# A change to a kernel

A Trainium2 kernel in raw Bass. Each change is traced through the code before it is run; then its result is given, and at the end why.

## The inputs

From the reference program:

~~~python
D_MODEL = 1024
BATCH = 1
SEQ = 1024
DEPTH = 1
MEM_LEN = 256
EPS = 1e-6
CONV_WIDTH = 3
A_WIDTH = D_MODEL // 2
HEAD_DIM = 64
ATTN_WIDTH = D_MODEL // 2
N_Q_HEADS = ATTN_WIDTH // HEAD_DIM
N_KV_HEADS = N_Q_HEADS // 4
KV_WIDTH = N_KV_HEADS * HEAD_DIM
WINDOW = 128
BLOCK = 128
ROPE_THETA = 500000.0
ROT_DIM = HEAD_DIM // 4
MEM_HEADS = 4
MEM_HEAD_DIM = D_MODEL // 8
MEM_WIDTH = MEM_HEADS * MEM_HEAD_DIM
N_BRANCHES = 3
IN_SIZES = (A_WIDTH, A_WIDTH, A_WIDTH, A_WIDTH,
            ATTN_WIDTH, KV_WIDTH, KV_WIDTH, ATTN_WIDTH,
            MEM_WIDTH, MEM_WIDTH,
            N_BRANCHES * D_MODEL)
IN_WIDTH = sum(IN_SIZES)
kernel_name = "hybrid_gated_conv_swa_memxattn_block"
_drawn_inputs = setup_inputs
def setup_inputs(seed: int = 0) -> dict:
    key = jax.random.key(seed)
    ks = jax.random.split(key, 14)
    f32 = jnp.float32
    nrm = lambda k, shape, fan_in: jax.random.normal(k, shape, f32) * (fan_in ** -0.5)
    gain = lambda k, shape: 1.0 + 0.05 * jax.random.normal(k, shape, f32)
    return {
        "x": jax.random.normal(ks[0], (BATCH, SEQ, D_MODEL), f32),
        "mem": jax.random.normal(ks[1], (BATCH, MEM_LEN, D_MODEL), f32),
        "g_pre": gain(ks[2], (DEPTH, D_MODEL)),
        "w_in": nrm(ks[3], (DEPTH, D_MODEL, IN_WIDTH), D_MODEL),
        "w_conv": nrm(ks[4], (DEPTH, CONV_WIDTH, A_WIDTH), CONV_WIDTH),
        "attn_sink": 0.5 * jax.random.normal(ks[5], (DEPTH, N_Q_HEADS), f32),
        "g_mem": gain(ks[6], (DEPTH, D_MODEL)),
        "w_mem_kv": nrm(ks[7], (DEPTH, D_MODEL, 2 * MEM_WIDTH), D_MODEL),
        "w_up_a": nrm(ks[8], (DEPTH, A_WIDTH, D_MODEL), A_WIDTH),
        "w_up_b": nrm(ks[9], (DEPTH, ATTN_WIDTH, D_MODEL), ATTN_WIDTH),
        "w_up_m": nrm(ks[10], (DEPTH, MEM_WIDTH, D_MODEL), MEM_WIDTH),
        "w_out": nrm(ks[11], (DEPTH, D_MODEL, D_MODEL), D_MODEL),
        "g_post": gain(ks[12], (DEPTH, D_MODEL)),
    }
def setup_inputs(seed=0):
    import zlib
    import numpy as np
    out = dict(_drawn_inputs(seed))
    spreads = {}
    factors = {'attn_sink': 64.0, 'g_mem': 8.0, 'w_up_b': 5.012}
    for name, (base, spread) in spreads.items():
        noise = np.random.default_rng([zlib.crc32(name.encode()), seed]).standard_normal(out[name].shape)
        drawn = base * np.exp(spread * noise) if base else spread * noise
        out[name] = __import__('jax').numpy.asarray(drawn.astype(out[name].dtype))
    for name, factor in factors.items():
        out[name] = (out[name] * factor).astype(out[name].dtype)
    return out
~~~

## The kernel

This version passes the check below. Parts that the changes do not touch are left out, as marked.

~~~python
from contextlib import ExitStack, contextmanager
import numpy as np
import concourse.bass as bass
from concourse import mybir
P = 128
D = 1024
SEQ = 1024
KC = D // P
NB = SEQ // P
HALF = 512
AW = D // 2
AC = AW // P
HEAD = 64
GROUP = 4
HEADS = 8
MEM = 256
MHEADS = 4
WIN = 3 * P
EPS = 1e-6
ROPE_THETA = 500000.0
ROT = HEAD // 4
F32 = mybir.dt.float32
F32R = mybir.dt.float32r
ALU = mybir.AluOpType
ACT = mybir.ActivationFunctionType
AX = mybir.AxisListType
T_QKV = 0
T_CONV = T_QKV + 2 + AC
T_MA = T_CONV + 4 * AC
T_ZB = T_MA + 2 * KC
T_MQ = T_ZB + AC
T_MEM = T_MQ + AC
T_MB = T_MEM + 2 * MHEADS
T_ZM = T_MB + 2 * KC
T_MM = T_ZM + AC
T_OUT = T_MM + 2 * KC
# ... lines 37 to 42 left out
def await_count(eng, sem, count):
    if not (isinstance(count, int) and count == 0):
        eng.wait_ge(sem, count)
class Chain:
    def __init__(self, eng, sem):
        self.eng, self.sem, self.base, self.inside, self.turn = eng, sem, 0, 0, None
    def link(self, ins):
        self.inside += 1
        ins.then_inc(self.sem, 1)
        at = self.base + self.inside
        if self.turn is not None:
            i, first, per = self.turn
            at = (i - first) * per + at if first else i * per + at
        self.eng.wait_ge(self.sem, at)
    @contextmanager
    def loop(self, first, end, per):
        self.base, self.inside = self.base + self.inside, 0
        with self.eng.Fori(first, end) as i:
            self.turn = (i, first, per)
            yield i
        assert self.inside == per, (self.inside, per)
        self.base, self.inside, self.turn = self.base + per * (end - first), 0, None
def hybrid_layer(nc, x, mem, w8, wup, wmem, wout, g_pre, g_mem, g_post, w_conv, sink,
                 cos, sin, mask, ident_in, out):
    ctx = ExitStack()
    with ctx:
        def sb(name, shape, dt=F32):
            return ctx.enter_context(nc.sbuf_tensor(name, shape, dt))
        def psum(name, shape):
            return ctx.enter_context(nc.psum_tensor(name, shape, F32))
        def sem(name):
            return ctx.enter_context(nc.semaphore(name))
# ... lines 75 to 79 left out
        raw = sb("raw", [P, 2, D])
        w_hi = sb("w_hi", [P, 2, D], F32R)
        w_lo = sb("w_lo", [P, 2, D], F32R)
        with nc.sbuf_tensor("area_a", [P, AREA_A], F32) as area_a:
# ... lines 84 to 91 left out
        st = sb("st", [P, 12, 8])
# ... lines 93 to 108 left out
        rot_t = area_m[:, ROT0:ROT0 + SEQ]
        vT = area_m[:, VT0:VT0 + SEQ]
        mkT = area_a[:, MK0:MK0 + MHEADS * MEM].rearrange("p (h m) -> p h m", h=MHEADS)
        mv = area_a[:, MV0:MV0 + 2 * AW].rearrange("p (b d) -> p b d", b=2)
        memx = area_a[:, MX0:MX0 + 2 * D].rearrange("p (b d) -> p b d", b=2)
        mn_hi = area_r[:, MNH0:MNH0 + KC * MEM].rearrange("p (k m) -> p k m", k=KC)
        mn_lo = area_r[:, MNL0:MNL0 + KC * MEM].rearrange("p (k m) -> p k m", k=KC)
        mprobs = area_a[:, MP0:MP0 + MHEADS * MEM].rearrange("p (h m) -> p h m", h=MHEADS)
        mprobsT = area_a[:, MPT0:MPT0 + 2 * MHEADS * P].rearrange("p (b h q) -> p b h q", b=2, h=MHEADS)
        mqz = area_a[:, MQZ0:MQZ0 + MHEADS * P].rearrange("p (h q) -> p h q", h=MHEADS)
        wout_raw = area_a[:, 0:KC * D]
        gpostb = area_a[:, GP0:GP0 + D]
        tout = area_a[:, TO0:TO0 + 2 * D].rearrange("p (b d) -> p b d", b=2)
        wo_hi = h_hi[:, :, :].rearrange("p k s -> p (k s)")
        wo_lo = h_lo[:, :, :].rearrange("p k s -> p (k s)")
        mb_hi = w_hi[:, :, :].rearrange("p b d -> p (b d)")
        mb_lo = w_lo[:, :, :].rearrange("p b d -> p (b d)")
        pm = psum("pm", [P, 2, SEQ])
        sa = psum("sa", [P, 3, HALF])
        pv = psum("pv", [P, HALF])
        x_landed = [sem(f"x_landed{b}") for b in range(NB)]
        ident_landed = sem("ident_landed")
        small_landed = sem("small_landed")
        st_cleared = sem("st_cleared")
        rope_landed = sem("rope_landed")
# ... lines 134 to 138 left out
        stored = [sem(f"stored{p}") for p in range(2)]
# ... lines 140 to 143 left out
        tile_done = sem("tile_done")
        up_half_done = sem("up_half_done")
        drained = [sem(f"drained{p}") for p in range(2)]
        swapped, roped = sem("swapped"), sem("roped")
        v_turned, v_made = sem("v_turned"), sem("v_made")
        sig_made, y_made, y_hi_made, y_ready = sem("sig_made"), sem("y_made"), sem("y_hi_made"), sem("y_ready")
        q_staged, v_staged = sem("q_staged"), sem("v_staged")
        scored, masked, nm_ready, exped = sem("scored"), sem("masked"), sem("nm_ready"), sem("exped")
        p_ready, turned, pt_act, pt_dve = sem("p_ready"), sem("turned"), sem("pt_act"), sem("pt_dve")
        pv_done, o_taken = sem("pv_done"), sem("o_taken")
        memx_ready, mem_turned, mn_made = sem("memx_ready"), sem("mem_turned"), sem("mn_made")
        mq_staged, mscored, mnm_ready, mexped = sem("mq_staged"), sem("mscored"), sem("mnm_ready"), sem("mexped")
        mp_ready, mturned, merged_done = sem("mp_ready"), sem("mturned"), sem("merged_done")
        wo_hi_made, wo_lo_made = sem("wo_hi_made"), sem("wo_lo_made")
        mb_hi_made, mb_lo_made = sem("mb_hi_made"), sem("mb_lo_made")
        sq_made, out_var, out_root, out_ready = sem("sq_made"), sem("out_var"), sem("out_root"), sem("out_ready")
        act_chain, dve_chain = sem("act_chain"), sem("dve_chain")
        block = ctx.enter_context(nc.Block())
        @block.sync
        def _(sp):
            for b in range(NB):
                sp.dma_start(area_m[:, b * D:(b + 1) * D], x[b * P:(b + 1) * P, :]).then_inc(x_landed[b], 16)
                if b == 1:
                    sp.dma_start(ident[:, :], ident_in).then_inc(ident_landed, 16)
                    sp.dma_start(gpre[:, :], g_pre).then_inc(ident_landed, 16)
                if b == 5:
                    sp.dma_start(raw[:, 0, :], w8[0]).then_inc(raw_landed[0], 16)
            sp.dma_start(raw[:, 1, :], w8[1]).then_inc(raw_landed[1], 16)
            for dst, src in ((gmem[:, :], g_mem), (wconv[:, :, :], w_conv), (sinkb[:, :], sink), (maskb[:, :], mask)):
                sp.dma_start(dst, src).then_inc(small_landed, 16)
# ... lines 174 to 176 left out
            with sp.Fori(1, T_MA // 2) as i:
                for p in range(2):
                    sp.wait_ge(lo_made, 2 * i + (p - 1))
                    sp.dma_start(raw[:, p, :], w8[2 * i + p]).then_inc(raw_landed[p], 16)
            def merge_loads(sp, i, t0, w8_0, up0):
                sp.wait_ge(lo_made, 2 * i + (t0 - 1))
                sp.dma_start(raw[:, 0, :], w8[i + w8_0]).then_inc(raw_landed[0], 16)
                sp.wait_ge(lo_made, 2 * i + t0)
                sp.dma_start(raw[:, 1, 0:AW], wup[i + up0]).then_inc(raw_landed[1], 16)
            with sp.Fori(0, KC) as i:
                merge_loads(sp, i, T_MA, T_MA, 0)
            n8 = T_MA + KC
            with sp.Fori(0, AC) as i:
                for p in range(2):
                    sp.wait_ge(lo_made, 2 * i + (T_ZB + p - 1))
                    sp.dma_start(raw[:, p, :], w8[2 * i + (n8 + p)]).then_inc(raw_landed[p], 16)
            n8 += 2 * AC
            sp.wait_ge(pv_done, 2 * NB)
            for b in range(2):
                sp.dma_start(memx[:, b, :], mem[b * P:(b + 1) * P, :]).then_inc(mem_landed, 16)
            with sp.Fori(0, MHEADS) as i:
                for p in range(2):
                    sp.wait_ge(lo_made, 2 * i + (T_MEM + p - 1))
                    sp.dma_start(raw[:, p, :], wmem[2 * i + p]).then_inc(raw_landed[p], 16)
            with sp.Fori(0, KC) as i:
                merge_loads(sp, i, T_MB, n8, KC)
            n8 += KC
            with sp.Fori(0, AC // 2) as i:
                for p in range(2):
                    sp.wait_ge(lo_made, 2 * i + (T_ZM + p - 1))
                    sp.dma_start(raw[:, p, :], w8[2 * i + (n8 + p)]).then_inc(raw_landed[p], 16)
            n8 += AC
            with sp.Fori(0, KC) as i:
                merge_loads(sp, i, T_MM, n8, 2 * KC)
            sp.wait_ge(y_ready, 3 * AC)
            for n in range(2):
                sp.dma_start(wout_raw[:, n * KC * HALF:(n + 1) * KC * HALF], wout[n]).then_inc(wout_landed[n], 16)
            sp.dma_start(gpostb, g_post).then_inc(gpost_landed, 16)
            sp.wait_ge(lo_made, T_OUT)
            for p in range(2):
                sp.dma_start(raw[:, p, :], x[p * P:(p + 1) * P, :]).then_inc(xres_landed[p], 16)
            with sp.Fori(0, NB // 2 - 1) as i:
                for p in range(2):
                    sp.wait_ge(out_ready, 2 * i + (p + 1))
                    sp.dma_start(out[bass.ds((2 * i + p) * P, P), :], tout[:, p, :]).then_inc(stored[p], 16)
                    sp.dma_start(raw[:, p, :], x[bass.ds((2 * i + (p + 2)) * P, P), :]).then_inc(xres_landed[p], 16)
            for b in range(NB - 2, NB):
                sp.wait_ge(out_ready, b + 1)
                sp.dma_start(out[b * P:(b + 1) * P, :], tout[:, b % 2, :]).then_inc(stored[b % 2], 16)
            for p in range(2):
                sp.wait_ge(stored[p], 16 * (NB // 2))
        @block.gpsimd
        def _(pool):
            def low_part(p, nth, width=D):
                pool.wait_ge(hi_made, nth)
                nc.gpsimd.tensor_tensor(w_lo[:, p, 0:width], raw[:, p, 0:width], w_hi[:, p, 0:width].bitcast(F32),
                                        ALU.subtract).then_inc(lo_made, 1)
            low_part(0, 1)
            pool.wait_ge(x_turned, 8)
            nc.gpsimd.memset(q_swap, 0.0).then_inc(rope_landed, 16)
            low_part(1, 2)
            for t0, end, width in ((2, T_MA, D), (T_MA, T_ZB, AW), (T_ZB, T_MEM, D),
                                   (T_MB + 2, T_ZM, AW), (T_ZM, T_MM, D), (T_MM, T_OUT, AW)):
                if t0 == T_MB + 2:
                    pool.wait_ge(lo_made, t0)
                with pool.Fori(t0 // 2, end // 2) as i:
                    low_part(0, 2 * i + 1)
                    low_part(1, 2 * i + 2, width)
        @block.tensor
        def _(pe):
            def product(t_half, p, chunks, src_hi, src_lo, nth, first=0, last=None, ready=None):
                last = 2 * chunks if last is None else last
                if first == 0:
                    await_count(pe, drained[p], t_half)
                for step in range(first, last):
                    half, k = divmod(step, chunks)
# ... lines 253 to 262 left out
                    if step == 2 * chunks - 1:
                        mm.then_inc(tile_done, 1)
                    elif k == chunks - 1 and chunks == AC:
                        mm.then_inc(up_half_done, 1)
            def from_h(i, t0, q=0, first=0, last=None, ready=None):
                product((t0 + q) // 2 + i, q % 2, KC, h_hi, h_lo, 2 * i + (t0 + q + 1),
                        first, last, ready)
            def from_y(i, t0, first=0, last=None):
                product(t0 // 2 + i, 1, AC, y_hi, y_lo, 2 * i + (t0 + 2), first, last)
            spare = [sa[:, 0, :], sa[:, 1, :], sa[:, 2, :], pv[:, :]]
            def turn_x(n):
                half, k = divmod(n, KC)
                if k == 0:
                    pe.wait_ge(xs_made, 2 * half + 2)
                if n >= 4:
                    pe.wait_ge(h_made, n - 3)
                for b in range(4):
                    src = area_m[:, (4 * half + b) * D + k * P:(4 * half + b) * D + (k + 1) * P]
                    mm = pe.transpose(spare[n % 4][:, b * P:(b + 1) * P], src, ident[:, :])
                mm.then_inc(x_turned, 1)
            def turn_then_wait(step):
                if step % KC == 0:
                    for n in range(step, step + 4):
                        turn_x(n)
                elif step % KC <= 4:
                    turn_x(step + 3)
                pe.wait_ge(h_made, step + 1)
# ... lines 290 to 300 left out
            def conv_tile(j, q):
                product(2 * j + (T_CONV + q) // 2, q % 2, KC, h_hi, h_lo, 4 * j + (T_CONV + q + 1))
# ... lines 303 to 305 left out
            def scores(i, g, window):
                if g == 0:
                    pe.wait_ge(q_staged, i + 1)
                for h in range(GROUP):
                    b = h % 2
                    if h < 2:
                        await_count(pe, pt_dve, 2 * i + g)
                        await_count(pe, pt_act, 4 * i + 2 * g)
                        pe.wait_ge(v_made, 2)
                    else:
                        pe.wait_ge(masked, 8 * i + (4 * g + h - 1))
                    pe.matmul(sa[:, b, 0:WIN], qz[:, g, h, :], window, start=True, stop=True).then_inc(scored, 1)
            def turn_probs(i, g):
                pe.wait_ge(p_ready, 2 * i + (g + 1))
                for j, bank in enumerate((2, 0, 1)):
                    for h in range(GROUP):
                        mm = pe.transpose(sa[:, bank, h * P:(h + 1) * P], probs[:, h, j * P:(j + 1) * P], ident[:, :])
                    mm.then_inc(turned, 1)
            def values(i, g):
                if g == 0:
                    pe.wait_ge(v_staged, i + 1)
                    await_count(pe, o_taken, i)
                for j in range(3):
                    if j == 1:
                        pe.wait_ge(pt_dve, 2 * i + (g + 1))
                    else:
                        pe.wait_ge(pt_act, 4 * i + (2 * g + 1 + j // 2))
                    mm = pe.matmul(pv[:, :], vwin[:, j, g, :], probsT[:, j, :, :].rearrange("p h q -> p (h q)"),
                                   start=(g == 0 and j == 0), stop=(g == 1 and j == 2))
                mm.then_inc(pv_done, 1)
# ... lines 336 to 375 left out
            for n in range(MHEADS):
# ... lines 377 to 379 left out
                for which, (w, m) in enumerate(parts):
                    if which == 2:
                        pe.wait_ge(lo_made, t + 1)
                    for k in range(KC):
                        mm = pe.matmul(pm[:, p, 0:MEM], w[:, p, k * P:(k + 1) * P], m[:, k, :],
                                       start=(which == 0 and k == 0), stop=(which == 2 and k == KC - 1))
                mm.then_inc(tile_done, 1)
            pe.wait_ge(drained[1], (T_MEM + MHEADS) // 2)
            for n in range(MHEADS):
                p, t = n % 2, T_MEM + MHEADS + n
                pe.wait_ge(hi_made, t + 1)
                for which, (w, m) in enumerate(parts):
                    if which == 2:
                        pe.wait_ge(lo_made, t + 1)
                    for kk in range(2):
                        for b in range(2):
# ... lines 396 to 399 left out
                            if n < MHEADS - 1 and which == 0 and kk == 0 and b == 0:
                                mm.then_inc(drained[p], 1)
                mm.then_inc(tile_done, 1)
            with pe.Fori(0, KC) as i:
                from_h(i, T_MB, 0, 0, 3)
                pe.wait_ge(mq_staged, i + 1)
                pe.wait_ge(drained[1], (T_MEM + 8) // 2)
                for b in range(2):
                    pe.wait_ge(*((pt_act, i + 4 * NB), (pt_dve, i + 2 * NB))[b])
                    for h in range(2 * b, 2 * b + 2):
                        mm = pe.matmul(sa[:, b, (h % 2) * MEM:(h % 2 + 1) * MEM], mqz[:, h, :], mkT[:, h, :],
                                       start=True, stop=True)
                    mm.then_inc(mscored, 1)
                from_h(i, T_MB, 0, 3)
                pe.wait_ge(mp_ready, i + 1)
                for b in range(2):
                    for h in range(MHEADS):
                        mm = pe.transpose(sa[:, b, h * P:(h + 1) * P], mprobs[:, h, b * P:(b + 1) * P], ident[:, :])
                    mm.then_inc(mturned, 1)
                pe.wait_ge(y_ready, 2 * AC)
                from_y(i, T_MB, 0, 6)
# ... lines 421 to 423 left out
                for h in range(MHEADS):
                    for b in range(2):
                        mm = pe.matmul(pv[:, h * P:(h + 1) * P], mv[:, b, h * P:(h + 1) * P], mprobsT[:, b, h, :],
                                       start=(b == 0), stop=(b == 1))
                mm.then_inc(pv_done, 1)
                from_y(i, T_MB, 6)
            with pe.Fori(0, AC // 2) as i:
                for q in range(2):
                    from_h(i, T_ZM, q)
            with pe.Fori(0, KC) as i:
                from_h(i, T_MM)
                pe.wait_ge(y_ready, 3 * AC)
                from_y(i, T_MM)
            def out_block(i, p, first=False):
                b_no = 2 * i + p
                pe.wait_ge(drained[p], T_OUT // 2 + i)
                pe.wait_ge(mb_hi_made, b_no + 2)
                pe.wait_ge(mb_lo_made, b_no + 2)
                for half in range(2):
                    for k in range(KC):
                        if first:
                            pe.wait_ge(wo_lo_made, half * KC + k + 1)
                        n = half * KC + k
                        hi = mb_hi[:, (p * KC + k) * P:(p * KC + k + 1) * P]
                        lo = mb_lo[:, (p * KC + k) * P:(p * KC + k + 1) * P]
                        dst = pm[:, p, half * HALF:(half + 1) * HALF]
                        pe.matmul(dst, hi, wo_hi[:, n * HALF:(n + 1) * HALF], start=(k == 0), stop=False)
                        pe.matmul(dst, lo, wo_hi[:, n * HALF:(n + 1) * HALF], start=False, stop=False)
                        mm = pe.matmul(dst, hi, wo_lo[:, n * HALF:(n + 1) * HALF], start=False, stop=(k == KC - 1))
                mm.then_inc(tile_done, 1)
            out_block(0, 0, first=True)
            out_block(0, 1)
            with pe.Fori(1, NB // 2) as i:
                for p in range(2):
                    out_block(i, p)
        @block.scalar
        def _(act):
            def split_next(p, t_half, nth):
                act.wait_ge(raw_landed[p], 16 * t_half + 16)
                nc.scalar.activation(w_hi[:, p, :], raw[:, p, :], ACT.Copy).then_inc(hi_made, 1)
            def after_tile(t0, per, i, p):
                act.wait_ge(tile_done, per * i + (t0 + 1))
                split_next(p, (per // 2) * i + (t0 + 2) // 2, per * i + (t0 + 3))
            act.wait_ge(st_cleared, 1)
            nc.scalar.activation(st[:, 11, 0:1], st[:, 10, 0:1], ACT.Sqrt)
            def high_of_h(n):
                half, k = divmod(n, KC)
                bank = [sa[:, 0, :], sa[:, 1, :], sa[:, 2, :], pv[:, :]][n % 4]
                act.wait_ge(x_turned, n + 1)
                nc.scalar.activation(h_hi[:, k, half * HALF:(half + 1) * HALF], bank, ACT.Identity,
                                     scale=gpre[:, k:k + 1]).then_inc(h_hi_made, 1)
            def square_sum(b):
                act.wait_ge(x_landed[b], 16)
                nc.scalar.activation(area_a[:, b * D:(b + 1) * D], area_m[:, b * D:(b + 1) * D],
                                     ACT.Square, accum_out=st[:, 0, b:b + 1]).then_inc(ssq_act, 1)
            def roots(pair):
                cols = slice(2 * pair, 2 * pair + 2)
                act.wait_ge(var_made, pair + 1)
                nc.scalar.activation(st[:, 2, cols], st[:, 1, cols], ACT.Sqrt).then_inc(root_made, 1)
            for b in range(5):
                square_sum(b)
# ... lines 485 to 502 left out
            for q in range(2 + AC):
                p = q % 2
                act.wait_ge(tile_done, q + 1)
                if q == 1:
                    nc.scalar.copy(vT, pm[:, 1, :]).then_inc(drained[1], 1)
                else:
                    n = q if q == 0 else q - 1
# ... lines 510 to 527 left out
            def conv_tiles(j):
                act.wait_ge(tile_done, 4 * j + (T_CONV + 1))
                act.wait_ge(drained[1], 2 * j + T_CONV // 2)
                nc.scalar.copy(conv_c, pm[:, 0, :]).then_inc(drained[0], 1)
                split_next(0, 2 * j + (T_CONV + 2) // 2, 4 * j + (T_CONV + 3))
                after_tile(T_CONV + 1, 4, j, 1)
                after_tile(T_CONV + 2, 4, j, 0)
            def conv_z(j):
                act.wait_ge(tile_done, 4 * j + (T_CONV + 4))
                act.wait_ge(drained[1], 2 * j + (T_CONV // 2 + 1))
                nc.scalar.activation(sig, pm[:, 1, :], ACT.Sigmoid).then_inc(sig_made, 1)
                split_next(1, 2 * j + (T_CONV + 5) // 2, 4 * j + (T_CONV + 6))
                act.wait_ge(y_made, j + 1)
                nc.scalar.activation(y_hi[:, j, :], sig, ACT.Copy).then_inc(y_hi_made, 1)
# ... lines 542 to 544 left out
            def exps(i, g):
                act.wait_ge(nm_ready, 2 * i + (g + 1))
                nc.scalar.activation(st[:, 4, 4:8], st[:, 4, 0:4], ACT.Exp)
                for h in range(GROUP):
                    ins = nc.scalar.activation(probs[:, h, :], probs[:, h, :], ACT.Exp,
                                               bias=st[:, 3, h:h + 1], accum_out=st[:, 5, h:h + 1])
                ins.then_inc(exped, 1)
            def take_probs(i, g):
                await_count(act, pv_done, 2 * i + g)
                for n, (j, bank) in enumerate(((0, 2), (2, 1))):
                    act.wait_ge(turned, 6 * i + (3 * g + j + 1))
                    nc.scalar.copy(probsT[:, j, :, :],
                                   sa[:, bank, :].rearrange("p (h q) -> p h q", h=GROUP)).then_inc(pt_act, 1)
            def merge_a(i):
                take_probs(i, 0)
                exps(i, 1)
                act.wait_ge(tile_done, 2 * i + (T_MA + 1))
                act.wait_ge(drained[1], i + T_MA // 2)
                nc.scalar.activation(sig, pm[:, 0, :], ACT.Sigmoid).then_inc(drained[0], 1)
                split_next(0, i + (T_MA + 2) // 2, 2 * i + (T_MA + 3))
                take_probs(i, 1)
                act.wait_ge(tile_done, 2 * i + (T_MA + 2))
                split_next(1, i + (T_MA + 2) // 2, 2 * i + (T_MA + 4))
# ... lines 568 to 575 left out
            def gated(i, q, t0, n0):
                p = q
                act.wait_ge(tile_done, 2 * i + (t0 + q + 1))
                act.wait_ge(y_ready, 2 * i + (n0 + q))
                nc.scalar.activation(sig, pm[:, p, :], ACT.Sigmoid).then_inc(sig_made, 1)
                split_next(p, i + (t0 + q + 2) // 2, 2 * i + (t0 + q + 3))
                act.wait_ge(y_made, 2 * i + (n0 + q + 1))
                nc.scalar.activation(y_hi[:, 2 * i + q, :], sig, ACT.Copy).then_inc(y_hi_made, 1)
# ... lines 584 to 591 left out
            for n in range(2 * MHEADS):
                p, t = n % 2, T_MEM + n
                act.wait_ge(tile_done, t + 1)
                if n < MHEADS:
                    nc.scalar.copy(mkT[:, n, :], pm[:, p, 0:MEM]).then_inc(drained[p], 1)
                elif n == 2 * MHEADS - 1:
                    nc.scalar.copy(mv, pm[:, 1, :].rearrange("p (b d) -> p b d", b=2)).then_inc(drained[1], 1)
                split_next(p, (t + 2) // 2, t + 3)
            act.wait_ge(y_ready, 2 * AC)
            with act.Fori(0, KC) as i:
# ... lines 602 to 606 left out
                ins.then_inc(mexped, 1)
                act.wait_ge(tile_done, 2 * i + (T_MB + 1))
                nc.scalar.activation(sig, pm[:, 0, :], ACT.Sigmoid).then_inc(drained[0], 1)
                split_next(0, i + (T_MB + 2) // 2, 2 * i + (T_MB + 3))
                act.wait_ge(mturned, 2 * i + 1)
                act.wait_ge(pv_done, i + 2 * NB)
                nc.scalar.copy(mprobsT[:, 0, :, :],
                               sa[:, 0, :].rearrange("p (h q) -> p h q", h=MHEADS)).then_inc(pt_act, 1)
                act.wait_ge(tile_done, 2 * i + (T_MB + 2))
                split_next(1, i + (T_MB + 2) // 2, 2 * i + (T_MB + 4))
            act.wait_ge(merged_done, KC)
            with act.Fori(0, AC // 2) as i:
                for q in range(2):
                    gated(i, q, T_ZM, 2 * AC)
            def gate_m(i, more):
                act.wait_ge(tile_done, 2 * i + (T_MM + 1))
                act.wait_ge(merged_done, i + KC)
                nc.scalar.activation(sig, pm[:, 0, :], ACT.Sigmoid).then_inc(drained[0], 1)
                if more:
                    split_next(0, i + (T_MM + 2) // 2, 2 * i + (T_MM + 3))
                    act.wait_ge(tile_done, 2 * i + (T_MM + 2))
                    split_next(1, i + (T_MM + 2) // 2, 2 * i + (T_MM + 4))
            act.wait_ge(y_ready, 3 * AC)
# ... lines 630 to 632 left out
            def wout_high(steps):
                for n in steps:
                    act.wait_ge(wout_landed[n // KC], 16)
                    nc.scalar.activation(wo_hi[:, n * HALF:(n + 1) * HALF], wout_raw[:, n * HALF:(n + 1) * HALF],
                                         ACT.Copy).then_inc(wo_hi_made, 1)
            def merged_high(p, at, k0=0, k1=KC):
                dst = mb_hi[:, (p * KC + k0) * P:(p * KC + k1) * P].rearrange("p (k q) -> p k q", k=k1 - k0)
                nc.scalar.activation(dst, merged[:, k0:k1, at], ACT.Copy).then_inc(mb_hi_made, 1)
            merged_high(0, slice(0, P), 0, KC - 1)
            wout_high(range(2))
            act.wait_ge(merged_done, 2 * KC)
            merged_high(0, slice(0, P), KC - 1)
            wout_high(range(2, 2 * KC))
            act.wait_ge(tile_done, T_OUT)
            merged_high(1, slice(P, 2 * P))
            def out_block(i, p, more):
                act.wait_ge(tile_done, 2 * i + (T_OUT + p + 1))
                await_count(act, stored[p], 16 * i)
                nc.scalar.activation(tout[:, p, :], pm[:, p, :], ACT.Square,
                                     accum_out=st[:, 6, p:p + 1]).then_inc(sq_made, 1)
                if more:
                    merged_high(p, bass.ds((2 * i + (p + 2)) * P, P))
                act.wait_ge(out_var, 2 * i + (p + 1))
                nc.scalar.activation(st[:, 8, p:p + 1], st[:, 7, p:p + 1], ACT.Sqrt).then_inc(out_root, 1)
            for p in range(2):
                out_block(0, p, True)
            with act.Fori(1, NB // 2 - 1) as i:
                for p in range(2):
                    out_block(i, p, True)
            for p in range(2):
                out_block(NB // 2 - 1, p, False)
        @block.vector
        def _(dve):
            chain = Chain(dve, dve_chain)
            link = chain.link
            def inv_root(var, root, r, t):
                link(nc.vector.reciprocal(r, root))
                link(nc.vector.tensor_tensor(t, r, r, ALU.mult))
                link(nc.vector.tensor_tensor(t, t, var, ALU.mult))
                link(nc.vector.tensor_scalar(t, t, -0.5, 1.5, ALU.mult, ALU.add))
                link(nc.vector.tensor_tensor(r, r, t, ALU.mult))
            nc.vector.memset(st[:, :, :], 0.0).then_inc(st_cleared, 1)
            dve.wait_ge(st_cleared, 1)
            def scale_pair(pair):
                cols = slice(2 * pair, 2 * pair + 2)
                dve.wait_ge(ssq_act, 2 * pair + 2)
                nc.vector.tensor_scalar(st[:, 1, cols], st[:, 0, cols], 1.0 / D, EPS, ALU.mult,
                                        ALU.add).then_inc(var_made, 1)
                dve.wait_ge(var_made, pair + 1)
                dve.wait_ge(root_made, pair + 1)
                inv_root(st[:, 1, cols], st[:, 2, cols], st[:, 9, cols], st[:, 10, cols])
                for b in range(2 * pair, 2 * pair + 2):
                    ins = nc.vector.tensor_scalar(area_m[:, b * D:(b + 1) * D], area_m[:, b * D:(b + 1) * D],
                                                  st[:, 9, b:b + 1], None, ALU.mult)
                ins.then_inc(xs_made, 1)
# ... lines 688 to 703 left out
            for n in range(1 + AC):
                dst = kT if n == 0 else qT[:, n - 1, :]
                dve.wait_ge(drained[0 if n == 0 else (n + 1) % 2], 1 if n == 0 else (n + 1) // 2 + 1)
                link(nc.vector.tensor_tensor(dst, q_raw, cosb, ALU.mult))
                dve.wait_ge(swapped, 64 * (n + 1))
                link(nc.vector.tensor_tensor(rot_t, q_swap, sinb, ALU.mult))
                nc.vector.tensor_tensor(dst, dst, rot_t, ALU.add).then_inc(roped, 1)
            dve.wait_ge(small_landed, 64)
            nc.vector.memset(conv_cu[:, 0:1], 0.0)
            link(nc.vector.memset(conv_cu[:, SEQ + 1:SEQ + 2], 0.0))
            def tap_weight(j, tap):
                return wconv[:, tap, j:j + 1] if isinstance(j, int) else wconv[:, tap, bass.ds(j, 1)]
            def conv_tiles(j):
                dve.wait_ge(tile_done, 4 * j + (T_CONV + 2))
                dve.wait_ge(drained[0], 2 * j + (T_CONV // 2 + 1))
                nc.vector.tensor_tensor(conv_cu[:, 1:SEQ + 1], pm[:, 1, :], conv_c, ALU.mult).then_inc(drained[1], 1)
                dve.wait_ge(drained[1], 2 * j + (T_CONV // 2 + 1))
                link(nc.vector.tensor_scalar(conv_t, conv_cu[:, 0:SEQ], tap_weight(j, 0), None, ALU.mult))
                for tap in (1, 2):
                    link(nc.vector.scalar_tensor_tensor(out=conv_t, in0=conv_cu[:, tap:tap + SEQ],
                                                        scalar=tap_weight(j, tap), in1=conv_t,
                                                        op0=ALU.mult, op1=ALU.add))
                dve.wait_ge(tile_done, 4 * j + (T_CONV + 3))
                nc.vector.tensor_tensor(conv_t, pm[:, 0, :], conv_t, ALU.mult).then_inc(drained[0], 1)
            def conv_z(j):
                dve.wait_ge(sig_made, j + 1)
                dve.wait_ge(drained[0], 2 * j + (T_CONV // 2 + 2))
                nc.vector.tensor_tensor(sig, pm[:, 1, :], sig, ALU.mult).then_inc(drained[1], 1)
                dve.wait_ge(drained[1], 2 * j + (T_CONV // 2 + 2))
                nc.vector.tensor_tensor(sig, conv_t, sig, ALU.mult).then_inc(y_made, 1)
                dve.wait_ge(y_hi_made, j + 1)
                nc.vector.tensor_tensor(y_lo[:, j, :], sig, y_hi[:, j, :].bitcast(F32),
                                        ALU.subtract).then_inc(y_ready, 1)
                dve.wait_ge(y_ready, j + 1)
# ... lines 738 to 744 left out
            def stage_q(at):
                link(nc.vector.tensor_copy(qz[0:HEAD, 0, :, :], qT[0:HEAD, :, at]))
                nc.vector.tensor_copy(qz[HEAD:P, 1, :, :], qT[HEAD:P, :, at]).then_inc(q_staged, 1)
# ... lines 748 to 760 left out
            def softmax_tail(i, g):
                dve.wait_ge(exped, 2 * i + (g + 1))
                link(nc.vector.tensor_tensor(st[:, 5, 4:8], st[:, 5, 0:4], st[:, 4, 4:8], ALU.add))
                link(nc.vector.reciprocal(st[:, 6, 0:4], st[:, 5, 4:8]))
                for h in range(GROUP):
                    ins = nc.vector.tensor_scalar(probs[:, h, :], probs[:, h, :], st[:, 6, h:h + 1], None, ALU.mult)
                ins.then_inc(p_ready, 1)
            def take_probs(i, g):
                dve.wait_ge(turned, 6 * i + (3 * g + 2))
                await_count(dve, pv_done, 2 * i + g)
                nc.vector.tensor_copy(probsT[:, 1, :, :],
                                      sa[:, 0, :].rearrange("p (h q) -> p h q", h=GROUP)).then_inc(pt_dve, 1)
            def take_output(i, at):
                dve.wait_ge(pv_done, 2 * i + 2)
                nc.vector.tensor_copy(qT[:, :, at], pv[:, :].rearrange("p (c q) -> p c q", c=AC)).then_inc(o_taken, 1)
            def merge_a(i, window, mask_at, before, after):
                if before is not None:
                    take_output(i - 1, before)
                link(nc.vector.tensor_copy(vwin[:, :, 0, 0:HEAD], vtok[:, window, 0:HEAD]))
                nc.vector.tensor_copy(vwin[:, :, 1, HEAD:P], vtok[:, window, HEAD:P]).then_inc(v_staged, 1)
                softmax_tail(i, 0)
                take_probs(i, 0)
                softmax_head(i, 1, mask_at)
                softmax_tail(i, 1)
                if after is not None:
                    stage_q(after)
                take_probs(i, 1)
            def gate_up_a(i):
                dve.wait_ge(tile_done, 2 * i + (T_MA + 2))
                dve.wait_ge(drained[0], i + (T_MA // 2 + 1))
                at = i if isinstance(i, int) else bass.ds(i, 1)
                nc.vector.tensor_tensor(merged[:, at, :], sig, pm[:, 1, :], ALU.mult).then_inc(drained[1], 1)
            LINKS_A = 10
# ... lines 794 to 809 left out
            def gated(i, q, t0, n0):
                p = q
                dve.wait_ge(sig_made, 2 * i + (n0 + q + 1))
                nc.vector.tensor_tensor(sig, pm[:, p, :], sig, ALU.mult).then_inc(drained[p], 1)
                dve.wait_ge(drained[p], i + ((t0 + q) // 2 + 1))
                at = bass.ds(2 * i + q, 1)
                nc.vector.tensor_tensor(sig, qT[:, at, :], sig, ALU.mult).then_inc(y_made, 1)
                dve.wait_ge(y_hi_made, 2 * i + (n0 + q + 1))
                nc.vector.tensor_tensor(y_lo[:, at, :], sig, y_hi[:, at, :].bitcast(F32),
                                        ALU.subtract).then_inc(y_ready, 1)
                dve.wait_ge(y_ready, 2 * i + (n0 + q + 1))
# ... lines 821 to 835 left out
            def take_mq(q):
                dve.wait_ge(tile_done, T_MQ + q + 1)
                nc.vector.tensor_copy(qT[:, q, :], pm[:, q % 2, :]).then_inc(drained[q % 2], 1)
# ... lines 839 to 850 left out
            def memory_low(n):
                width = AW if n == T_MB + 1 - T_MEM else D
                dve.wait_ge(lo_made, T_MEM + n)
                dve.wait_ge(hi_made, T_MEM + n + 1)
                nc.vector.tensor_tensor(w_lo[:, n % 2, 0:width], raw[:, n % 2, 0:width],
                                        w_hi[:, n % 2, 0:width].bitcast(F32), ALU.subtract).then_inc(lo_made, 1)
# ... lines 857 to 864 left out
            def stage_mq(at):
                nc.vector.tensor_copy(mqz, qT[:, :, at]).then_inc(mq_staged, 1)
            def merge_in(i, t0, n0):
                dve.wait_ge(tile_done, 2 * i + (t0 + 2))
                dve.wait_ge(drained[0], i + (t0 // 2 + 1))
                nc.vector.tensor_tensor(sig, sig, pm[:, 1, :], ALU.mult).then_inc(drained[1], 1)
                dve.wait_ge(drained[1], i + (t0 // 2 + 1))
                at = i if isinstance(i, int) else bass.ds(i, 1)
                nc.vector.tensor_tensor(merged[:, at, :], merged[:, at, :], sig, ALU.add).then_inc(merged_done, 1)
# ... lines 874 to 894 left out
            LINKS_B = 3
# ... lines 896 to 907 left out
            def wout_low(steps):
                for n in steps:
                    dve.wait_ge(wo_hi_made, n + 1)
                    nc.vector.tensor_tensor(wo_lo[:, n * HALF:(n + 1) * HALF], wout_raw[:, n * HALF:(n + 1) * HALF],
                                            wo_hi[:, n * HALF:(n + 1) * HALF].bitcast(F32),
                                            ALU.subtract).then_inc(wo_lo_made, 1)
            def merged_low(p, at, nth, k0=0, k1=KC):
                cols = slice((p * KC + k0) * P, (p * KC + k1) * P)
                dve.wait_ge(mb_hi_made, nth)
                nc.vector.tensor_tensor(mb_lo[:, cols].rearrange("p (k q) -> p k q", k=k1 - k0), merged[:, k0:k1, at],
                                        mb_hi[:, cols].bitcast(F32).rearrange("p (k q) -> p k q", k=k1 - k0),
                                        ALU.subtract).then_inc(mb_lo_made, 1)
            def last_merge(half):
                cols = slice(half * HALF, (half + 1) * HALF)
                if half == 0:
                    dve.wait_ge(up_half_done, 3 * KC)
                    link(nc.vector.tensor_tensor(sig[:, cols], sig[:, cols], pm[:, 1, cols], ALU.mult))
                else:
                    dve.wait_ge(tile_done, T_OUT)
                    nc.vector.tensor_tensor(sig[:, cols], sig[:, cols], pm[:, 1, cols], ALU.mult).then_inc(drained[1], 1)
                    dve.wait_ge(drained[1], T_OUT // 2)
                nc.vector.tensor_tensor(merged[:, KC - 1, cols], merged[:, KC - 1, cols], sig[:, cols],
                                        ALU.add).then_inc(merged_done, 1)
            dve.wait_ge(drained[0], T_OUT // 2)
            merged_low(0, slice(0, P), 1, 0, KC - 1)
            last_merge(0)
            wout_low(range(1))
            merged_low(0, slice(0, P), 2, KC - 1)
            wout_low(range(1, KC))
            last_merge(1)
            wout_low(range(KC, 2 * KC))
            merged_low(1, slice(P, 2 * P), 3)
            dve.wait_ge(gpost_landed, 16)
            def out_block(i, p, more):
                dve.wait_ge(sq_made, 2 * i + (p + 1))
                var, root, r, t = (st[:, n, p:p + 1] for n in (7, 8, 9, 10))
                nc.vector.tensor_scalar(var, st[:, 6, p:p + 1], 1.0 / D, EPS, ALU.mult, ALU.add).then_inc(out_var, 1)
                dve.wait_ge(out_var, 2 * i + (p + 1))
                if more:
                    merged_low(p, bass.ds((2 * i + (p + 2)) * P, P), 2 * i + (p + 4))
                dve.wait_ge(out_root, 2 * i + (p + 1))
                inv_root(var, root, r, t)
                nc.vector.scalar_tensor_tensor(out=tout[:, p, :], in0=pm[:, p, :], scalar=r, in1=gpostb,
                                               op0=ALU.mult, op1=ALU.mult).then_inc(drained[p], 1)
                dve.wait_ge(drained[p], i + (T_OUT // 2 + 1))
                dve.wait_ge(xres_landed[p], 16 * i + 16)
                nc.vector.tensor_tensor(tout[:, p, :], tout[:, p, :], raw[:, p, :], ALU.add).then_inc(out_ready, 1)
            with chain.loop(0, NB // 2 - 1, 10) as i:
                for p in range(2):
                    out_block(i, p, True)
            for p in range(2):
                out_block(NB // 2 - 1, p, False)
def _units(np_, w, order):
    rows = w.shape[0]
    u = w.reshape(rows // P, P, w.shape[1] // P, P)[:, :, order, :]
    return np_.ascontiguousarray(u.transpose(2, 1, 0, 3)).reshape(len(order), P, rows)
def _tables():
    half = ROT // 2
    inv = np.power(np.float64(ROPE_THETA), -np.arange(half) * (2.0 / ROT)).astype(np.float32)
    ang = (np.arange(SEQ, dtype=np.float32)[None, :] * inv[:, None]).astype(np.float64)
    cos, sin = np.ones((P, SEQ), np.float32), np.zeros((P, SEQ), np.float32)
    for row in (0, HEAD):
        cos[row:row + half] = cos[row + half:row + ROT] = np.cos(ang)
        sin[row:row + half], sin[row + half:row + ROT] = -np.sin(ang), np.sin(ang)
# ... lines 972 to 976 left out
    return cos, sin, strip, np.eye(P, dtype=np.float32)
def kernel(x, mem, g_pre, w_in, w_conv, attn_sink, g_mem, w_mem_kv, w_up_a, w_up_b, w_up_m, w_out, g_post):
# ... lines 979 to 985 left out
    cols = [np.arange(b_k, b_k + P), np.arange(b_v, b_v + P), b_q + pair]
# ... lines 987 to 1000 left out
    def columns(g):
        return np.ascontiguousarray(np.asarray(g)[0].reshape(-1, P).T)
# ... lines 1003 to 1011 left out
    ins = [nc.dram_tensor(f"in_{n}", a.shape, F32, kind="ExternalInput").ap() for n, a in arrays.items()]
    out = nc.dram_tensor("out_0", (SEQ, D), F32, kind="ExternalOutput").ap()
# ... lines 1014 to 1017 left out
~~~

## The check

Each version is built for the chip and then run in the instruction-level simulator with its race detector on. The run must end, and the outputs must be finite and agree with the reference within bounds. A version can fail by a data race, a semaphore race, a deadlock, NaN or inf, wrong values, a read of memory that it has not written, or a refusal by the build. The simulator fills memory that was never written with NaN and refuses most reads of bytes that still belong to an earlier tile. The race detector takes semaphore waits and drains, with what follows from them, as order. Queue order serves between TensorE's matmuls and transposes, except in the row-tile case below; on another engine it does not order a compute instruction's write after an earlier compute instruction's read, whatever the distance. It also counts as data races, when nothing orders them, two engines on one PSUM bank and 32-partition quadrant, reads included; two matmuls from different row tiles of one tiling mode into one bank and quadrant; and two Pool instructions in which different Q7 cores both read or both write the same 16 partitions, the cores being counted from each operand's start partition. A wait on an engine's compute instruction covers its earlier compute instructions. Most reads of SBUF or PSUM bytes last written under another tensor's name are refused, padding included.

## Change 1, to the kernel above

~~~diff
--- before.py
+++ after.py
@@ -118,6 +118,7 @@
         mqz = area_a[:, MQZ0:MQZ0 + MHEADS * P].rearrange("p (h q) -> p h q", h=MHEADS)
         wout_raw = area_a[:, 0:KC * D]
         gpostb = area_a[:, GP0:GP0 + D]
+        squares = area_a[:, 0:2 * D].rearrange("p (b d) -> p b d", b=2)
         tout = area_a[:, TO0:TO0 + 2 * D].rearrange("p (b d) -> p b d", b=2)
         wo_hi = h_hi[:, :, :].rearrange("p k s -> p (k s)")
         wo_lo = h_lo[:, :, :].rearrange("p k s -> p (k s)")
@@ -156,6 +157,7 @@
         mp_ready, mturned, merged_done = sem("mp_ready"), sem("mturned"), sem("merged_done")
         wo_hi_made, wo_lo_made = sem("wo_hi_made"), sem("wo_lo_made")
         mb_hi_made, mb_lo_made = sem("mb_hi_made"), sem("mb_lo_made")
+        out_half_done = sem("out_half_done")
         sq_made, out_var, out_root, out_ready = sem("sq_made"), sem("out_var"), sem("out_root"), sem("out_ready")
         act_chain, dve_chain = sem("act_chain"), sem("dve_chain")
         block = ctx.enter_context(nc.Block())
@@ -220,11 +222,14 @@
                     sp.wait_ge(out_ready, 2 * i + (p + 1))
                     sp.dma_start(out[bass.ds((2 * i + p) * P, P), :], tout[:, p, :]).then_inc(stored[p], 16)
                     sp.dma_start(raw[:, p, :], x[bass.ds((2 * i + (p + 2)) * P, P), :]).then_inc(xres_landed[p], 16)
-            for b in range(NB - 2, NB):
-                sp.wait_ge(out_ready, b + 1)
-                sp.dma_start(out[b * P:(b + 1) * P, :], tout[:, b % 2, :]).then_inc(stored[b % 2], 16)
-            for p in range(2):
-                sp.wait_ge(stored[p], 16 * (NB // 2))
+            sp.wait_ge(out_ready, NB - 1)
+            sp.dma_start(out[SEQ - 2 * P:SEQ - P, :], tout[:, 0, :]).then_inc(stored[0], 16)
+            for half in range(2):
+                sp.wait_ge(out_ready, NB + half)
+                cols = slice(half * HALF, (half + 1) * HALF)
+                sp.dma_start(out[SEQ - P:SEQ, cols], tout[:, 1, cols]).then_inc(stored[1], 16)
+            sp.wait_ge(stored[0], 16 * (NB // 2))
+            sp.wait_ge(stored[1], 16 * (NB // 2 + 1))
         @block.gpsimd
         def _(pool):
             def low_part(p, nth, width=D):
@@ -434,7 +439,7 @@
                 from_h(i, T_MM)
                 pe.wait_ge(y_ready, 3 * AC)
                 from_y(i, T_MM)
-            def out_block(i, p, first=False):
+            def out_block(i, p, first=False, last=False):
                 b_no = 2 * i + p
                 pe.wait_ge(drained[p], T_OUT // 2 + i)
                 pe.wait_ge(mb_hi_made, b_no + 2)
@@ -450,12 +455,16 @@
                         pe.matmul(dst, hi, wo_hi[:, n * HALF:(n + 1) * HALF], start=(k == 0), stop=False)
                         pe.matmul(dst, lo, wo_hi[:, n * HALF:(n + 1) * HALF], start=False, stop=False)
                         mm = pe.matmul(dst, hi, wo_lo[:, n * HALF:(n + 1) * HALF], start=False, stop=(k == KC - 1))
+                    if half == 0 and last:
+                        mm.then_inc(out_half_done, 1)
                 mm.then_inc(tile_done, 1)
             out_block(0, 0, first=True)
             out_block(0, 1)
-            with pe.Fori(1, NB // 2) as i:
+            with pe.Fori(1, NB // 2 - 1) as i:
                 for p in range(2):
                     out_block(i, p)
+            out_block(NB // 2 - 1, 0)
+            out_block(NB // 2 - 1, 1, last=True)
         @block.scalar
         def _(act):
             def split_next(p, t_half, nth):
@@ -645,11 +654,18 @@
             wout_high(range(2, 2 * KC))
             act.wait_ge(tile_done, T_OUT)
             merged_high(1, slice(P, 2 * P))
-            def out_block(i, p, more):
-                act.wait_ge(tile_done, 2 * i + (T_OUT + p + 1))
-                await_count(act, stored[p], 16 * i)
-                nc.scalar.activation(tout[:, p, :], pm[:, p, :], ACT.Square,
-                                     accum_out=st[:, 6, p:p + 1]).then_inc(sq_made, 1)
+            def out_block(i, p, more, last=False):
+                if last:
+                    act.wait_ge(out_half_done, 1)
+                    nc.scalar.activation(squares[:, p, 0:HALF], pm[:, p, 0:HALF], ACT.Square,
+                                         accum_out=st[:, 6, 2:3]).then_inc(sq_made, 1)
+                    act.wait_ge(tile_done, T_OUT + NB)
+                    nc.scalar.activation(squares[:, p, HALF:D], pm[:, p, HALF:D], ACT.Square,
+                                         accum_out=st[:, 6, 3:4]).then_inc(sq_made, 1)
+                else:
+                    act.wait_ge(tile_done, 2 * i + (T_OUT + p + 1))
+                    nc.scalar.activation(squares[:, p, :], pm[:, p, :], ACT.Square,
+                                         accum_out=st[:, 6, p:p + 1]).then_inc(sq_made, 1)
                 if more:
                     merged_high(p, bass.ds((2 * i + (p + 2)) * P, P))
                 act.wait_ge(out_var, 2 * i + (p + 1))
@@ -659,8 +675,8 @@
             with act.Fori(1, NB // 2 - 1) as i:
                 for p in range(2):
                     out_block(i, p, True)
-            for p in range(2):
-                out_block(NB // 2 - 1, p, False)
+            out_block(NB // 2 - 1, 0, False)
+            out_block(NB // 2 - 1, 1, False, last=True)
         @block.vector
         def _(dve):
             chain = Chain(dve, dve_chain)
@@ -938,25 +954,39 @@
             wout_low(range(KC, 2 * KC))
             merged_low(1, slice(P, 2 * P), 3)
             dve.wait_ge(gpost_landed, 16)
-            def out_block(i, p, more):
-                dve.wait_ge(sq_made, 2 * i + (p + 1))
+            def out_block(i, p, more, last=False):
+                halves = [slice(0, HALF), slice(HALF, D)] if last else [slice(0, D)]
+                def times_g(cols):
+                    return nc.vector.tensor_tensor(tout[:, p, cols], pm[:, p, cols], gpostb[:, cols], ALU.mult)
+                await_count(dve, stored[p], 16 * i)
                 var, root, r, t = (st[:, n, p:p + 1] for n in (7, 8, 9, 10))
-                nc.vector.tensor_scalar(var, st[:, 6, p:p + 1], 1.0 / D, EPS, ALU.mult, ALU.add).then_inc(out_var, 1)
+                total = st[:, 6, p:p + 1]
+                if last:
+                    dve.wait_ge(sq_made, NB)
+                    link(times_g(halves[0]))
+                    dve.wait_ge(sq_made, NB + 1)
+                    link(nc.vector.tensor_tensor(total, st[:, 6, 2:3], st[:, 6, 3:4], ALU.add))
+                else:
+                    dve.wait_ge(sq_made, 2 * i + (p + 1))
+                nc.vector.tensor_scalar(var, total, 1.0 / D, EPS, ALU.mult, ALU.add).then_inc(out_var, 1)
                 dve.wait_ge(out_var, 2 * i + (p + 1))
+                times_g(halves[-1]).then_inc(drained[p], 1)
                 if more:
                     merged_low(p, bass.ds((2 * i + (p + 2)) * P, P), 2 * i + (p + 4))
                 dve.wait_ge(out_root, 2 * i + (p + 1))
                 inv_root(var, root, r, t)
-                nc.vector.scalar_tensor_tensor(out=tout[:, p, :], in0=pm[:, p, :], scalar=r, in1=gpostb,
-                                               op0=ALU.mult, op1=ALU.mult).then_inc(drained[p], 1)
                 dve.wait_ge(drained[p], i + (T_OUT // 2 + 1))
                 dve.wait_ge(xres_landed[p], 16 * i + 16)
-                nc.vector.tensor_tensor(tout[:, p, :], tout[:, p, :], raw[:, p, :], ALU.add).then_inc(out_ready, 1)
-            with chain.loop(0, NB // 2 - 1, 10) as i:
+                for cols in halves:
+                    nc.vector.scalar_tensor_tensor(out=tout[:, p, cols], in0=tout[:, p, cols], scalar=r,
+                                                   in1=raw[:, p, cols], op0=ALU.mult, op1=ALU.add).then_inc(out_ready, 1)
+            for p in range(2):
+                out_block(0, p, True)
+            with chain.loop(1, NB // 2 - 1, 10) as i:
                 for p in range(2):
                     out_block(i, p, True)
-            for p in range(2):
-                out_block(NB // 2 - 1, p, False)
+            out_block(NB // 2 - 1, 0, False)
+            out_block(NB // 2 - 1, 1, False, last=True)
 def _units(np_, w, order):
     rows = w.shape[0]
     u = w.reshape(rows // P, P, w.shape[1] // P, P)[:, :, order, :]
~~~

### Trace

**Step 1. The diff in order.**
- `squares`: new view of `area_a`, columns 0..2047.
- `out_half_done`: new semaphore.
- SP tail: block 6 is stored whole and block 7 in two column halves. Waits are `out_ready` 7, 8, 9 and `stored` 64 and 80.
- PE `out_block`: `last` adds an increment after half 0. The loop is now 1..2, with block pair 3 unrolled.
- ACT `out_block`: Square now writes `squares`, with no `stored` wait. The last block squares in two halves into `st[:, 6, 2]` and `st[:, 6, 3]`.
- DVE `out_block`: `times_g` writes `tout` from `pm`, then a scalar-tensor-tensor forms `tout * r + raw`. It gains the `stored` wait. Block pair 0 leaves the loop.

**Step 2. `squares` over `wout_raw`.** Columns 0..2047 hold wout steps n = 0..3. Could ACT overwrite them while they are still needed? The first Square waits for `tile_done` T_OUT+1. PE raises that at the end of `out_block(0, 0, first=True)`, which waits `pe.wait_ge(wo_lo_made, half * KC + k + 1)` up to 16. Each `wout_low` waited for `wo_hi_made, n + 1`. So ACT's own reads, DVE's reads and the landing DMA all precede the overwrite by semaphore. ACT queue order is not needed for it.

**Step 3. `squares` against itself and against `tout`.** Nothing reads `squares`. A later write to slot p follows `act.wait_ge(out_var, ...)` of the earlier block, and `out_var` follows that block's `sq_made`, so write after write is ordered. TO0 and GP0 are defined in lines left out, so disjointness of 0..2047 from `tout` and `gpostb` cannot be added up here. `gpostb` is loaded alongside `wout_raw` in the passing code, which keeps it out of columns 0..8191. For `tout` no printed line decides, and no overlap is assumed.

**Step 4. `tout` reuse.** The writer is now DVE. `await_count(dve, stored[p], 16 * i)`: i=0 is a Python zero and is skipped; at i=1, 16 means store 0 of that parity has landed; at i=3, 48 means three stores. Each store was issued after `out_ready`, so it also follows the previous block's final DVE read and write of `tout[:, p]`. At block 0 the old contents of the region matter: DVE waits `sq_made` 1, which follows `tile_done` T_OUT+1 and therefore all earlier readers on PE and ACT, and DVE's own reads through `wo_lo_made`.

**Step 5. PSUM in ordinary blocks.** ACT reads `pm[:, p, :]`, then raises `sq_made`. DVE waits for it before `times_g(halves[-1]).then_inc(drained[p], 1)`. PE's next write of that slot waits `drained[p] >= T_OUT // 2 + i`. Releasing PSUM before `inv_root` is safe because the later step reads only `tout`, `r` and `raw`.

**Step 6. PSUM in the last block.** `pm`, `sa` and `pv` fill 4 + 3 + 1 banks, and each 512-column half is one 2 KiB bank. PE ends half 0 of slot 1 (bank 2 of `pm`, counting from 0) and raises `out_half_done`. ACT squares that bank while PE writes bank 3. Does DVE meet ACT in bank 2? `dve.wait_ge(sq_made, NB)` needs 8: seven from blocks 0..6 and one from the first half. So ACT has finished there. ACT enters bank 3 only after `tile_done` T_OUT+8, and DVE only after `sq_made` 9. The Trainium skill's PSUM page says different engines on one bank and quadrant at once collide, while different banks run clean. No pair here shares a bank unordered.

**Step 7. Statistics columns.** `st[:, 6, 2:4]` was last used by DVE in the softmax. ACT's new writes follow `tile_done` of the output phase, which depends on later DVE signals. DVE writes `total` = `st[:, 6, 1]` for block 7. Its earlier reader, block 5's variance, raised `out_var`, on which DVE itself waited. The addition is linked before `var` reads it. The vector engine page warns that DVE's drain does not make a same-engine read after write safe, and the link supplies the wait. `accum_out` into `st[:, 6, p]` at block b+2 follows the `out_var` wait of block b.

**Step 8. `r` and `t`.** `r` used to be protected through `drained[p]`, incremented by its reader. Now its reader is the final scalar-tensor-tensor, which increments `out_ready`. Is the next `reciprocal` into `st[:, 9, p]` ordered after that read? Path: `out_ready`, SP's store, `stored[p]`, DVE's wait at the same slot's next block. The path exists at i=1, 2 and 3. `t` is read only by linked instructions.

**Step 9. DVE read after write on `tout`.** Ordinary block: `times_g` raises `drained[p]` and DVE waits `i + (T_OUT // 2 + 1)` before the in-place step. Last block: half 0 is linked, half 1 uses `drained[1]`. `raw[:, p]` is covered by `xres_landed` 16(i+1), and its reload on SP follows `out_ready`.

**Step 10. Chain counts.** Block pair 0 adds ten links outside any loop. `chain.loop(1, NB // 2 - 1, 10)` folds them into the base. At i=1 the first wait is base+1 and at i=2 it is base+11. Each trip has two blocks of five links, so the assertion holds. After it the base rises by 20. Block 6 adds five, block 7 adds seven, all with constant counts.

**Step 11. Other counts.** `out_ready`: blocks 0..6 give 7, block 7 gives 8 and 9, as SP waits. `stored[1]`: 48 + 32 = 80 = 16·5. Two DMAs share that semaphore, which the DMA page warns about for intermediate values. The only wait after they start is the full 80, so no partial count can satisfy it. `mb_hi_made` for block 7 needs 9: three initial plus six from blocks 0..5. `out_var` and `out_root` end at 8.

**Step 12. Progress.** DVE's wait on `stored` needs only SP's store of a finished block. SP's reload follows without needing later DVE work. ACT's `out_var` wait follows its own `sq_made` increments. PE's last half needs `wo_lo` and `mb` data already made. No cycle forms.

**Step 13. Legality and values.** `times_g` takes one PSUM and one SBUF input. The final operation takes two SBUF tensors and an SBUF scalar, all starting at partition 0. `(pm·g)·r + x` equals the former result up to rounding. The two partial sums add to the full square sum, and the two stores cover columns 0..511 and 512..1023.

**Step 14. Weighing.** No fault stands. The riskiest new access is DVE's read of half 0 in PSUM while PE fills the other half, closed by `dve.wait_ge(sq_made, NB)` and the separate banks. The unseen offset TO0 leaves some doubt. The forecast is a pass.

Verdict before the run: it passes the check (chance of passing: 88 in 100).

### Result

The version passed the check.

## Why change 1 passed

A near version failed with a data race:

~~~text
PsumBankConflict: PSUM bank conflict (core 0): Activation READ(pm) and the earlier DVE READ(pm) both use PSUM bank 0, partitions 0-31, and nothing orders them: the earlier instruction is DVE instruction #710 and engine Activation is only synchronized with DVE instructions through #708.
Prior Instruction I-4497 : DVE TensorTensor wait:S[tile_done]>=91 out=[dt.float32@area_a_set+9216:[[12288, 128], [1, 1024]]] in=[dt.float32@pm_set:[[2048, 128], [1, 1024]], dt.float32@area_a_set+8192:[[12288, 128], [1, 1024]]] op=AluOpType.mult  update:S[drained0]++1
[cut]
~~~

From that version to this one:

~~~diff
--- before.py
+++ after.py
@@ -443,6 +443,4 @@
                 b_no = 2 * i + p
                 pe.wait_ge(drained[p], T_OUT // 2 + i)
-                if not (isinstance(i, int) and i == 0):
-                    pe.wait_ge(sq_made, 2 * i + (p - 1))
                 pe.wait_ge(mb_hi_made, b_no + 2)
                 pe.wait_ge(mb_lo_made, b_no + 2)
@@ -959,14 +957,12 @@
             def out_block(i, p, more, last=False):
                 halves = [slice(0, HALF), slice(HALF, D)] if last else [slice(0, D)]
+                def times_g(cols):
+                    return nc.vector.tensor_tensor(tout[:, p, cols], pm[:, p, cols], gpostb[:, cols], ALU.mult)
                 await_count(dve, stored[p], 16 * i)
-                if last:
-                    dve.wait_ge(out_half_done, 1)
-                    link(nc.vector.tensor_tensor(tout[:, p, 0:HALF], pm[:, p, 0:HALF], gpostb[:, 0:HALF], ALU.mult))
-                dve.wait_ge(tile_done, 2 * i + (T_OUT + p + 1))
-                nc.vector.tensor_tensor(tout[:, p, halves[-1]], pm[:, p, halves[-1]], gpostb[:, halves[-1]],
-                                        ALU.mult).then_inc(drained[p], 1)
                 var, root, r, t = (st[:, n, p:p + 1] for n in (7, 8, 9, 10))
                 total = st[:, 6, p:p + 1]
                 if last:
+                    dve.wait_ge(sq_made, NB)
+                    link(times_g(halves[0]))
                     dve.wait_ge(sq_made, NB + 1)
                     link(nc.vector.tensor_tensor(total, st[:, 6, 2:3], st[:, 6, 3:4], ALU.add))
@@ -975,4 +971,5 @@
                 nc.vector.tensor_scalar(var, total, 1.0 / D, EPS, ALU.mult, ALU.add).then_inc(out_var, 1)
                 dve.wait_ge(out_var, 2 * i + (p + 1))
+                times_g(halves[-1]).then_inc(drained[p], 1)
                 if more:
                     merged_low(p, bass.ds((2 * i + (p + 2)) * P, P), 2 * i + (p + 4))
~~~

The easiest place to break is the early multiply by the post gain: ACT's Square and DVE's `times_g` both read the same `pm` slot after one finished tile.

In the near version DVE waited only on `tile_done, 2 * i + (T_OUT + p + 1)`. T_OUT recounts to 90, so the message's `tile_done]>=91` is block 0. ACT's Square waits for the same count, and nothing ordered the two. The checker named bank 0, partitions 0-31, and the DVE TensorTensor; the ACT reader is likely that Square.

Here DVE waits `dve.wait_ge(sq_made, 2 * i + (p + 1))`, and `times_g(halves[-1])` stands after the variance. In the last block, `dve.wait_ge(sq_made, NB)` puts the first half after ACT has left bank 2, and `dve.wait_ge(sq_made, NB + 1)` does the same for bank 3.

Because `drained[p]` is raised after that wait, PE's `pe.wait_ge(drained[p], T_OUT // 2 + i)` also covers ACT's read.

The rule, that two engines must not be in one bank and quadrant unordered, reads included, comes from the check and the message. The Trainium skill's PSUM page reports the same collision, ScalarE read against VectorE read, measured on trn2. The near version on a chip: not run.

The trace in hindsight. The forecast was right. Steps 5 and 6 decided it, by placing `sq_made` between ACT's read and DVE's in every block. The recount agrees: 8 and 9 for `sq_made`, 9 for `out_ready` and for `mb_hi_made`, 80 for `stored[1]`, ten links a trip and seven in block 7. Step 3 left TO0 and GP0 open; the message prints offsets 9216 and 8192 in `area_a`, so `squares` at 0..2047 is clear of `tout` and `gpostb`. Step 7's claim about the last use of `st[:, 6, 2:4]` rested partly on left-out lines; the pass shows no race there.

To carry over. When an instruction that reads PSUM is moved earlier, check that it still waits for any other engine's read of that bank and quadrant, and not only for the matmul that filled it.
